# A change to a kernel

A Trainium2 kernel in Tile. Each change is traced through the code before it is run; then its result is given, and at the end why.

## The inputs

From the reference program:

~~~python
D_MODEL = 1024
BATCH = 1
SEQ = 1024
DEPTH = 1
GRID_W = 64
N_Q_HEADS = 16
N_KV_HEADS = 4
HEAD_DIM = 64
ROPE_THETA = 10000.0
Q_BLOCK = 128
SSD_EXPAND = 2
D_INNER = SSD_EXPAND * D_MODEL
SSD_HEAD_DIM = 64
N_SSD_HEADS = D_INNER // SSD_HEAD_DIM
N_SSD_GROUPS = 4
D_STATE = 128
D_CONV = 5
CHUNK = 128
D_FF = 4 * D_MODEL
EPS = 1e-6
ATTN_Q_DIM = N_Q_HEADS * HEAD_DIM
ATTN_KV_DIM = N_KV_HEADS * HEAD_DIM
CONV_DIM = D_INNER + 2 * N_SSD_GROUPS * D_STATE
D_IN_PROJ = ATTN_Q_DIM + 2 * ATTN_KV_DIM + CONV_DIM + D_INNER + 2 * N_SSD_HEADS + 2 * D_MODEL
kernel_name = "hybrid_gqa_ssd_griffin_merge_block"
_drawn_inputs = setup_inputs
def setup_inputs(seed: int = 0) -> dict:
    key = jax.random.key(seed)
    ks = jax.random.split(key, 20)
    f32 = jnp.float32
    L = DEPTH
    nrm = lambda k, shape, s: jax.random.normal(k, shape, f32) * s
    x = jax.random.normal(ks[0], (BATCH, SEQ, D_MODEL), f32)
    c = jax.random.normal(ks[1], (BATCH, D_MODEL), f32)
    w_ada = nrm(ks[2], (L, D_MODEL, 6 * D_MODEL), 0.5 * D_MODEL ** -0.5)
    b_ada = nrm(ks[3], (L, 6 * D_MODEL), 0.02)
    norm1_w = 1.0 + nrm(ks[4], (L, D_MODEL), 0.02)
    norm2_w = 1.0 + nrm(ks[5], (L, D_MODEL), 0.02)
    w_in = nrm(ks[6], (L, D_MODEL, D_IN_PROJ), D_MODEL ** -0.5)
    q_norm_w = 1.0 + nrm(ks[7], (L, HEAD_DIM), 0.02)
    k_norm_w = 1.0 + nrm(ks[8], (L, HEAD_DIM), 0.02)
    conv_w = nrm(ks[9], (L, D_CONV, CONV_DIM), D_CONV ** -0.5)
    conv_b = nrm(ks[10], (L, CONV_DIM), 0.02)
    A_log = jnp.log(jax.random.uniform(ks[11], (L, 2, N_SSD_HEADS), f32, 1.0, 16.0))
    dt0 = jnp.exp(jax.random.uniform(ks[12], (L, 2, N_SSD_HEADS), f32, np.log(1e-3), np.log(1e-1)))
    dt_bias = dt0 + jnp.log(-jnp.expm1(-dt0))
    ssd_D = 1.0 + nrm(ks[13], (L, N_SSD_HEADS), 0.02)
    ssd_norm_w = 1.0 + nrm(ks[14], (L, D_INNER), 0.02)
    w_attn_out = nrm(ks[15], (L, ATTN_Q_DIM, D_MODEL), ATTN_Q_DIM ** -0.5)
    w_ssd_out = nrm(ks[16], (L, D_INNER, D_MODEL), D_INNER ** -0.5)
    w_o = nrm(ks[17], (L, D_MODEL, D_MODEL), D_MODEL ** -0.5)
    w_mlp1 = nrm(ks[18], (L, D_MODEL, D_FF), D_MODEL ** -0.5)
    w_mlp2 = nrm(ks[19], (L, D_FF, D_MODEL), D_FF ** -0.5)
    return {"x": x, "c": c, "w_ada": w_ada, "b_ada": b_ada, "norm1_w": norm1_w, "norm2_w": norm2_w,
            "w_in": w_in, "q_norm_w": q_norm_w, "k_norm_w": k_norm_w, "conv_w": conv_w, "conv_b": conv_b,
            "A_log": A_log, "dt_bias": dt_bias, "ssd_D": ssd_D, "ssd_norm_w": ssd_norm_w,
            "w_attn_out": w_attn_out, "w_ssd_out": w_ssd_out, "w_o": w_o,
            "w_mlp1": w_mlp1, "w_mlp2": w_mlp2}
def setup_inputs(seed=0):
    import zlib
    import numpy as np
    out = dict(_drawn_inputs(seed))
    spreads = {}
    factors = {'norm1_w': 8.0,
     'norm2_w': 6.209,
     'q_norm_w': 8.0,
     'k_norm_w': 8.0,
     'conv_b': 27.682,
     'ssd_D': 64.0,
     'ssd_norm_w': 30.634}
    for name, (base, spread) in spreads.items():
        noise = np.random.default_rng([zlib.crc32(name.encode()), seed]).standard_normal(out[name].shape)
        drawn = base * np.exp(spread * noise) if base else spread * noise
        out[name] = __import__('jax').numpy.asarray(drawn.astype(out[name].dtype))
    for name, factor in factors.items():
        out[name] = (out[name] * factor).astype(out[name].dtype)
    return out
~~~

## The kernel

This version passes the check below. Parts that the changes do not touch are left out, as marked.

~~~python
from contextlib import ExitStack
import numpy as np
import concourse.bass as bass
import concourse.tile as tile
from concourse import mybir
from concourse._compat import with_exitstack
F32 = mybir.dt.float32
F32R = mybir.dt.float32r
BF16 = mybir.dt.bfloat16
AF = mybir.ActivationFunctionType
ALU = mybir.AluOpType
AX = mybir.AxisListType
PSUM = bass.MemoryType.PSUM
DRAM = bass.MemoryType.DRAM
P = 128
S = 1024
D = 1024
NT = S // P
KT = D // P
NH = 16
NKV = 4
HD = 64
DI = 2048
NSH = 32
NG = 4
DFF = 4096
EPS = 1e-6
OFF_K, OFF_V, OFF_X, OFF_B, OFF_C = 1024, 1280, 1536, 3584, 4096
OFF_Z, OFF_DT, OFF_G = 4608, 6656, 6720
QKV_N = 400
GATES_EARLY = 12
LEAD2 = 0
ZEARLY = 2
DT0, DTS = 12, 5
MSTEP = 2
L2 = 2
L0 = 18
HELD = 2
LOG = (1, 3)
# ... lines 40 to 45 stand in the diff
CACC = 3
PADS = 4
YC = 1.7
PSX = 4
SC0, SC1 = 26, 3.5
GATES = 16 - 2 * len(GPOS)
M3 = {mybir.EngineType.PE}
M2 = {mybir.EngineType.PE}
LEAD3 = 400
BIG = 1.5 * 2.0 ** 15
BAR = 1e30
def weave(tc, *streams, lead=0):
    st = [[g, float(total), 0.0, i] for i, (g, total) in enumerate(streams)]
    while st:
        for s in sorted(st, key=lambda e: e[2] / e[1]):
            try:
                if s[3] == 0 and lead:
                    with tc.high_priority(offset=lead):
                        cost = next(s[0])
                else:
                    cost = next(s[0])
            except StopIteration:
                st.remove(s)
                break
            if cost is not None:
                s[2] += cost
                break
# ... lines 73 to 78 left out
def block(ctx: ExitStack, tc: tile.TileContext, ia, out, upto=99, dbg=None):
    nc = tc.nc
    V, A, G, T = nc.vector, nc.scalar, nc.gpsimd, nc.tensor
    dma = nc.sync.dma_start
    adma = nc.scalar.dma_start
    x_in = ia["x"][0]
    w_ada, w_in = ia["w_ada"][0], ia["w_in"][0]
    w_ao, w_so, w_o = ia["w_attn_out"][0], ia["w_ssd_out"][0], ia["w_o"][0]
    w1, w2 = ia["w_mlp1"][0], ia["w_mlp2"][0]
    b_ada = ia["b_ada"][0]
    dp = ctx.enter_context(tc.tile_pool(name="dram", bufs=1, space=DRAM))
    def dram(name, shape):
        return dp.tile(shape, F32, name=name, tag=name)
    q1_d = [dram(f"q1_{h}", [P, S]) for h in range(NH)]
    k1_d = [dram(f"k1_{g}", [P, S]) for g in range(NKV)]
    k2_d = [dram(f"k2_{g}", [P, S]) for g in range(NKV)]
    v1_d = [dram(f"v1_{g}", [P, NT, P]) for g in range(NKV)]
# ... lines 96 to 107 left out
    g_d = [dram(f"g_{i}", [D]) for i in range(2)]
    r_d = [[dram(f"r_{p}_{b}", [P, 512]) for b in range(8)] for p in range(DFF // P // 2)]
    h12_d = [[dram(f"h12_{q}_{j}", [P, 512]) for j in range(KT // 2)] for q in range(2)]
    x1_d = [dram(f"x1_{t}", [P, D]) for t in range(NT)]
    cp = ctx.enter_context(tc.tile_pool(name="const", bufs=1))
    masks = cp.tile([P, 5, P], F32, name="masks")
    dma(masks[:, 0], ia["masks"][:, 0])
    ident, GT, LT, LE, GE = (masks[:, i, :] for i in range(5))
# ... lines 116 to 118 left out
    vecT = cp.tile([P, 104], F32, name="vecT")
    CB0, N1, N2, SN, BA = 0, 24, 32, 40, 56
    sc = cp.tile([P, 8], F32, name="sc")
    modc = cp.tile([P, 4, 8], F32, name="modc")
    s1 = cp.tile([P, 8], F32, name="s1")
# ... lines 124 to 129 left out
    def bc(ap, shape):
        return ap.to_broadcast(shape)
    def tt(e, o, a, b, op):
        e.tensor_tensor(out=o, in0=a, in1=b, op=op)
    def rstd(pool, y, ss, n, k, e=V):
        v = pool.tile([P, 64], F32, name="rs_v", tag="rs_v", bufs=2)[:, :k]
        t = pool.tile([P, 64], F32, name="rs_t", tag="rs_t", bufs=2)[:, :k]
        e.tensor_scalar(out=v, in0=ss, scalar1=1.0 / n, scalar2=EPS, op0=ALU.mult, op1=ALU.add)
        A.activation(y, v, AF.Abs_reciprocal_sqrt)
        tt(e, t, v, y, ALU.mult)
        tt(e, t, t, y, ALU.mult)
        e.tensor_scalar(out=t, in0=t, scalar1=-0.5, scalar2=1.5, op0=ALU.mult, op1=ALU.add)
        tt(e, y, y, t, ALU.mult)
    def split(hi, lo, src, e_hi=None, e_lo=None):
        (e_hi or A.copy)(hi, src)
        tt(e_lo or V, lo, src, hi.bitcast(F32), ALU.subtract)
# ... lines 146 to 149 left out
    def load_w(src, shape=(KT, P), e_lo=None):
        raw = wp.tile([P, *shape], F32, name="wraw", tag="wraw")
        dma(raw, src)
        hi = wp.tile([P, *shape], F32R, name="whi", tag="whi")
        lo = wp.tile([P, *shape], F32R, name="wlo", tag="wlo")
        split(hi, lo, raw, e_lo=e_lo)
        return hi, lo
    def w_cols(w, c0, k0=0):
        return w[k0 * P:(k0 + KT) * P, c0:c0 + P].rearrange("(k p) c -> p k c", p=P)
    def gemm_cm(ps_pool, tag, wsrcs, ahi, alo, evac, bufs=None, pair=False, then=None, e_lo=None):
# ... lines 160 to 166 left out
        for i, half in order:
            if half == 0 and i + 1 < n and i + 1 not in ws:
                ws[i + 1] = load_w(wsrcs[i + 1], e_lo=e_lo)
            hi, lo = ws[i]
            if 1:
                ps = ps_pool.tile([P, 512], F32, name=tag, tag=tag, bufs=bufs)
                for k in range(KT):
                    T.matmul(ps, hi[:, k], ahi[k][half], start=k == 0, stop=False)
                    T.matmul(ps, hi[:, k], alo[k][half], start=False, stop=False)
                    T.matmul(ps, lo[:, k], ahi[k][half], start=False, stop=k == KT - 1)
                    yield 0.65
                evac(i, half, ps)
    def mod_acc(pool, sl, bufs=3, mb=2):
        acc = pool.tile([P, D], F32, name="macc", tag="macc", bufs=mb)
        for k in range(KT):
            wt = pool.tile([P, D], F32, name="wada", tag="wada", bufs=bufs)
            dma(wt, w_ada[k * P:(k + 1) * P, sl * D:(sl + 1) * D])
            if k == 0:
                V.tensor_scalar(out=acc, in0=wt, scalar1=sc[:, 0:1], scalar2=None, op0=ALU.mult)
            else:
                V.scalar_tensor_tensor(out=acc, in0=wt, scalar=sc[:, k:k + 1], in1=acc, op0=ALU.mult, op1=ALU.add)
            yield 1
        return acc
    def mod_col(acc, sl, mi, ps):
        for j in range(8):
            T.matmul(ps[:, j:j + 1], acc[:, j * P:(j + 1) * P], ones[:, 0:1], start=True, stop=True)
        tt(V, modc[:, mi], ps[:, 0:8], vecT[:, BA + sl * 8:BA + sl * 8 + 8], ALU.add)
    def scale_col(dst, mi, n0):
        V.scalar_tensor_tensor(out=dst, in0=modc[:, mi], scalar=1.0, in1=vecT[:, n0:n0 + 8], op0=ALU.add, op1=ALU.mult)
    hhi, hlo = act_tiles("h", KT)
    tws = ExitStack()
    twp = tws.enter_context(tc.tile_pool(name="tw", bufs=1, side="right", reuse_waits="tile"))
    def load_tw(n, srcs, e_lo=None):
        raw = twp.tile([P, 2, 512], F32, name="traw", tag="traw", bufs=2)
        c0 = 0
        for src in srcs:
            w = src.shape[1]
            dma(raw[:, :, c0:c0 + w], src.rearrange("(k p) c -> p k c", p=P))
            c0 += w
        hi = twp.tile([P, 2, 512], F32R, name="twh", tag="twh", bufs=5)
        lo = twp.tile([P, 2, 512], F32R, name="twl", tag="twl", bufs=5)
        split(hi[:, :, :n], lo[:, :, :n], raw[:, :, :n], e_lo=e_lo)
        return hi, lo
    def qkv_loads(g, e_lo=None):
        return [lambda kh=kh: load_tw(QKV_N, [w_in[kh * 256:(kh + 1) * 256, o:o + n] for o, n in (
            (256 * g, 256), (OFF_K + 64 * g, 64), (OFF_V + 64 * g, 64), (OFF_DT + 16 * g, 16))], e_lo) for kh in range(4)]
    psqs = ExitStack()
# ... lines 214 to 322 stand in the diff
                T.matmul(o, hlo[k][half][:, sl], hi[:, k % 2, :n], start=False, stop=k == KT - 1)
                if k % 2:
                    yield 6 * n / 2400.0
            evac(t, o)
        return nxt
    def z_loads(g):
        return [lambda kh=kh: load_tw(512, [w_in[kh * 256:(kh + 1) * 256, OFF_Z + g * 512:OFF_Z + (g + 1) * 512]])
                for kh in range(4)]
    def z_evac(g):
        def evac(t, ps):
            zs = twp.tile([P, 512], F32, name="zst", tag="zst", bufs=2)
            A.activation(zs, ps, AF.Silu)
            adma(z_d[g][:, t], zs)
        return evac
    def mod_stream(pool, psum, part):
        for sl, mi, gt in ((3, 2, None), (4, 3, None), (2, None, g_d[0]), (5, None, g_d[1]))[2 * part:2 * part + 2]:
            acc = yield from mod_acc(pool, sl, bufs=2, mb=1)
            if gt is None:
                mod_col(acc, sl, mi, psum())
            else:
                row = pool.tile([1, D], F32, name="grow", tag="wada", bufs=2)
                dma(row, b_ada[sl * D:(sl + 1) * D].unsqueeze(0))
                for hf in range(2):
                    ns = slice(hf * 512, (hf + 1) * 512)
                    ps = psum()
                    T.matmul(ps[0:1], ones[:, 0:1], acc[:, ns], start=True, stop=True)
                    tt(V, row[:, ns], ps[0:1], row[:, ns], ALU.add)
                dma(gt.unsqueeze(0), row)
            yield 1
        if part == 0:
            scale_col(s2, 3, N2)
    with tc.tile_pool(name="p1", bufs=1, reuse_waits="tile") as p1, \
            tc.tile_pool(name="ps1", bufs=1, space=PSUM, reuse_waits="tile") as ps1:
        with tc.manual_schedule(engines={mybir.EngineType.SP}):
            rope = p1.tile([P, NT, 2, HD], F32, name="rope", tag="sq", bufs=1)
            dma(rope, ia["rope"].rearrange("(t p) a d -> p t a d", p=P))
            qkw = p1.tile([P, 2, HD], F32, name="qkw")
            dma(qkw[:, 0], ia["q_norm_w"][0].partition_broadcast(P))
            dma(qkw[:, 1], ia["k_norm_w"][0].partition_broadcast(P))
# ... lines 362 to 364 left out
            dma(dtb, ia["dt_bias"][0].rearrange("a h -> (a h)").partition_broadcast(P))
            dma(nA, ia["A_log"][0].rearrange("a h -> (a h)").partition_broadcast(P))
# ... lines 367 to 370 left out
        V.tensor_copy(identr, ident)
        tabs = []
        for i in range(2):
            tb = p1.tile([P, NT, 2, HD], F32, name=f"tab{i}")
            for a in range(2):
                tt(G, tb[:, :, a], rope[:, :, a], bc(qkw[:, i].unsqueeze(1), [P, NT, HD]), ALU.mult)
            tabs.append(tb)
        dtraw = p1.tile([P, NT, 64], F32, name="dtraw")
        def qkv_post(g, half, raw):
# ... lines 380 to 382 left out
            ss = p1.tile([P, 20], F32, name="qss", tag="qss", bufs=2)
            V.tensor_reduce(out=ss, in_=sq.rearrange("p t h d -> p (t h) d"), axis=AX.X, op=ALU.add)
            rs = p1.tile([P, 20], F32, name="qrs", tag="qrs", bufs=2)
            rstd(p1, rs, ss, HD, 20)
            qn = p1.tile([P, 4, 5, HD], F32, name="qn", tag="qn", bufs=1)
            tt(V, qn, raw[:, :, 0:320].rearrange("p t (h d) -> p t h d", h=5),
               bc(rs.rearrange("p (t h) -> p t h", t=4).unsqueeze(3), [P, 4, 5, HD]), ALU.mult)
            t1 = p1.tile([P, 4, 5, HD], F32, name="t1", tag="t1", bufs=1)
            for i, h0, h1 in ((0, 0, 4), (1, 4, 5)):
# ... lines 392 to 394 left out
                tt(G, qn[:, :, h0:h1], qn[:, :, h0:h1], bc(tab[:, :, 1].unsqueeze(2), [P, 4, n, HD]), ALU.mult)
# ... lines 396 to 405 left out
            def transposes(j):
                hs = slice(half * 512, (half + 1) * 512)
# ... lines 408 to 411 left out
                A.copy(st, ps.bitcast(F32))
                if j < 4:
                    adma(q1_d[4 * g + j][:, hs], st)
                else:
                    adma(k1_d[g][0:HD, hs], st[0:HD])
                    adma(k1_d[g][HD:P, hs], st[0:HD])
                    adma(k2_d[g][0:HD, hs], st[HD:P])
                    adma(k2_d[g][HD:P, hs], st[HD:P])
            return [lambda j=j: transposes(j) for j in range(5)]
        todo = []
        def run_todo(after):
            if todo and todo[0][0] <= after:
                todo.pop(0)[1]()
        clock = [0]
        def pump(gen):
            while True:
                try:
                    next(gen)
                except StopIteration as e:
                    return e.value
                clock[0] += 1
                run_todo(clock[0])
        for g in range(NKV):
            raws = {}
            def evac(t, ps):
                half = t // 4
                if t % 4 == 0:
                    raws[half] = p1.tile([P, 4, QKV_N], F32, name="qkvr", tag="qkvr", bufs=2)
                A.copy(raws[half][:, t % 4], ps)
                if t % 4 == 3:
# ... lines 442 to 448 stand in the diff
            z2 = p1.tile([P, NT, 64], F32, name="dz2", tag="qkvr", bufs=2)
            pp = p1.tile([P, NT, 64], F32, name="dpp", tag="t1", bufs=1)
            tt(V, u, dtraw, bc(dtb.unsqueeze(1), [P, NT, 64]), ALU.add)
            A.activation(z, u, AF.Abs)
            A.activation(z, z, AF.Exp, scale=-1.0)
            V.tensor_scalar(out=z2, in0=z, scalar1=2.0, scalar2=None, op0=ALU.add)
            V.reciprocal(z2, z2)
            tt(V, z, z, z2, ALU.mult)
            tt(V, z2, z, z, ALU.mult)
            V.tensor_scalar(out=pp, in0=z2, scalar1=1.0 / 15, scalar2=None, op0=ALU.mult)
            for n in (13, 11, 9, 7, 5, 3):
                V.scalar_tensor_tensor(out=pp, in0=pp, scalar=1.0 / n, in1=z2, op0=ALU.add, op1=ALU.mult)
            V.scalar_tensor_tensor(out=pp, in0=pp, scalar=1.0, in1=z, op0=ALU.add, op1=ALU.mult)
            V.tensor_scalar(out=u, in0=u, scalar1=0.0, scalar2=None, op0=ALU.max)
            V.scalar_tensor_tensor(out=dt, in0=pp, scalar=2.0, in1=u, op0=ALU.mult, op1=ALU.add)
            V.tensor_scalar(out=z, in0=dt, scalar1=1e-37, scalar2=None, op0=ALU.max)
            A.activation(u, z, AF.Ln)
            A.activation(pp, u, AF.Exp, scale=-1.0)
            tt(V, pp, pp, z, ALU.mult)
            V.scalar_tensor_tensor(out=u, in0=pp, scalar=-1.0, in1=u, op0=ALU.add, op1=ALU.add)
            A.activation(nA, nA, AF.Exp)
            V.tensor_scalar(out=nA, in0=nA, scalar1=-1.0, scalar2=None, op0=ALU.mult)
            a = p1.tile([P, NT, 64], F32, name="da", tag="qkvr", bufs=2)
            tt(V, a, dt, bc(nA.unsqueeze(1), [P, NT, 64]), ALU.mult)
            yield
            a2 = p1.tile([P, 2, NT, 64], F32, name="a2", tag="qs", bufs=2)
            V.tensor_scalar(out=a2[:, 0], in0=a, scalar1=BIG, scalar2=None, op0=ALU.add)
            V.tensor_scalar(out=a2[:, 0], in0=a2[:, 0], scalar1=-BIG, scalar2=None, op0=ALU.add)
            tt(V, a2[:, 1], a, a2[:, 0], ALU.subtract)
            for nm, m, h0 in (("ef", LE, 0), ("sf", GT, 0), ("cf", ones, 0), ("eb", GE, 32), ("sb", LT, 32), ("cb", ones, 32)):
                if nm in ("ef", "eb"):
                    d = int(nm == "eb")
                    cs = p1.tile([P, 2, 2, 256], F32R, name="cs", tag="t1", bufs=1)
                    for b in range(2):
                        ps = ps1.tile([P, 512], F32, name="psd", tag="psd", bufs=2)
                        T.matmul(ps[:, :256], m, a2[:, b, :, h0:h0 + 32], start=True, stop=True)
                        src = ps[:, :256].rearrange("p (c g h) -> p h c g", c=NT, h=4)
                        hv, lv = (cs[:, b, q].rearrange("p (h c g) -> p h c g", h=4, c=NT) for q in range(2))
                        split(hv, lv, src)
                    yield
                    for q in range(4):
# ... lines 490 to 494 left out
                        A.copy(st[:, 0], pt[:, :256].rearrange("p (b l) -> p b l", b=2))
                        A.activation(st[:, 1], pt[:, :256].rearrange("p (b l) -> p b l", b=2), AF.Copy, scale=-1.0)
                        adma(cr_d[d][q].rearrange("(b p) l -> p b l", p=P), st[:, 0])
                        adma(cn_d[d][5 * q:5 * q + 4].rearrange("(b h) r l -> (h r) b l", h=2), st[:, 1])
# ... lines 499 to 502 left out
                    for q in range(2):
# ... lines 504 to 507 left out
                        A.copy(st[:, 0], pt.bitcast(F32)[:, :256].rearrange("p (b l) -> p b l", b=2))
                        adma(cn_d[d][20 + 4 * q:24 + 4 * q].rearrange("(b h) r l -> (h r) b l", h=2), st[:, 0])
# ... lines 510 to 512 left out
                A.activation(dec[nm], ps[:, :256].rearrange("p (c h) -> p c h", c=NT), AF.Exp)
# ... lines 514 to 517 left out
        for g in range(ZEARLY):
            zgen = gemm_tm(psq, "psq", 4, 512, None, z_evac(g), z_loads(g + 1) if g + 1 < NG else None, first)
            while True:
                try:
                    next(zgen)
                except StopIteration as e:
                    first = e.value
# ... lines 525 to 528 left out
                if n >= DT0 and (n - DT0) % DTS == 0:
                    next(dts, None)
                if n % MSTEP == 0:
                    next(mods, None)
        drain(dts)
        drain(mods)
        while todo:
            todo.pop(0)[1]()
    if upto <= 1:
        return dict(dt=dt, dec=dec, q1_d=q1_d, k1_d=k1_d, k2_d=k2_d, v1_d=v1_d)
    wp = ctx.enter_context(tc.tile_pool(name="wp", bufs=2, reuse_waits="tile"))
    HK = KT // 2
# ... lines 541 to 546 left out
    def w1_op(src, e_hi=None, e_lo=None):
        hi, lo = op_slot()
        split(hi, lo, src, e_hi, e_lo)
        return hi, lo
    def z_run(g, w, todo, step):
        zgen = gemm_tm(psq, "psq", 4, 512, None, z_evac(g), z_loads(g + 1) if g + 1 < NG else None, w)
        n = 0
        while True:
            try:
                next(zgen)
            except StopIteration as e:
                return e.value
            n += 1
            if n % step == 0:
                next(todo, None)
    with tc.tile_pool(name="p1m", bufs=1, reuse_waits="tile") as p1m, tc.tile_pool(name="ps1m", bufs=1, space=PSUM) as ps1m:
        mods = mod_stream(p1m, lambda: ps1m.tile([P, 512], F32, name="psm", tag="psm", bufs=2), 1)
        def spaced():
            for n in range(99):
                yield
                next(mods, None)
                yield
        with tc.manual_schedule(engines={mybir.EngineType.PE}):
            first = z_run(2, first, spaced(), 1)
# ... lines 571 to 573 left out
    H11, H12, H21, H22 = ([(hhi[k + j][h], hlo[k + j][h]) for j in range(HK)] for k, h in ((0, 0), (0, 1), (HK, 0), (HK, 1)))
    U2, U3, U4 = ([tuple(stp.tile([P, 512], F32R, name=f"{n}{q}_{j}") for q in "hl") for j in range(HK)]
                  for n in ("u2", "u3", "u4"))
    with tc.tile_pool(name="p1b", bufs=1, reuse_waits="tile") as p1b:
        def diff(t, a, b):
            u = p1b.tile([P, 512], F32, name="df", tag="df", bufs=3)
            tt(G, t, a[0].bitcast(F32), b[0].bitcast(F32), ALU.subtract)
            tt(G, u, a[1].bitcast(F32), b[1].bitcast(F32), ALU.subtract)
            tt(G, t, t, u, ALU.add)
        def sums():
            for j in range(HK):
# ... lines 585 to 588 left out
                for q in range(2):
                    tt(G, t, t, H11[j][q].bitcast(F32), ALU.add)
                split(*U2[j], t)
                yield
                for q in range(2):
                    tt(G, t, t, H21[j][q].bitcast(F32), ALU.subtract)
# ... lines 595 to 597 left out
        z_run(3, first, todo, 2)
# ... lines 599 to 604 left out
    with tc.tile_pool(name="p2", bufs=1, reuse_waits="tile") as p2, \
# ... lines 606 to 608 left out
        def conv(i, pad):
            acc = accs.pop() if accs else acc_tile()
            A.activation(acc, pad[:, 0:S], AF.Identity, scale=cwT[:, i:i + 1], bias=vecT[:, CB0 + i:CB0 + i + 1])
            for k in range(1, 5):
                V.scalar_tensor_tensor(out=acc, in0=pad[:, k:k + S], scalar=cwT[:, 24 * k + i:24 * k + i + 1],
                                       in1=acc, op0=ALU.mult, op1=ALU.add)
            A.activation(acc, acc, AF.Silu)
            if i >= 20:
                adma(bc_d[i - 20][:, 1], acc)
                return
            if i >= 16:
                adma(bc_d[i - 16][:, 0], acc)
            late.append(lambda: to_tokens(i, acc))
        late = []
        def to_tokens(i, y):
            st = p2.tile([P, NT, P], F32, name="cst", tag="cst", bufs=2)
            for hf in range(2):
                pt = ps2.tile([P, 512], F32, name="pst", tag="pst", bufs=2)
                for c in range(4):
                    T.transpose(pt[:, c * P:(c + 1) * P], y[:, (hf * 4 + c) * P:(hf * 4 + c + 1) * P], ident)
                A.copy(st[:, hf * 4:hf * 4 + 4], pt.rearrange("p (c n) -> p c n", c=4))
            if i >= 16:
                adma(xb_d[i - 16][:, :, 512:640], st)
            else:
                adma(xb_d[i // 4][:, :, (i % 4) * P:(i % 4 + 1) * P], st)
# ... lines 634 to 637 left out
        def load_pair(p):
            cs = slice(pairs[p][2], pairs[p][2] + 2 * P)
            rs = []
            for h in range(2):
                t = p2_tile("r1", [P, HK, 2, P], 1) if h and p else wp.tile([P, HK, 2, P], F32, name="r0", tag="wraw")
                dma(t, w_in[h * HK * P:(h + 1) * HK * P, cs].rearrange("(k p) (a c) -> p k a c", p=P, c=P))
                rs.append(t)
            return rs
        def done(kind, i, pad):
            if kind == "conv":
                conv(i, pad)
            else:
                adma(gt_d[i], pad[:, 2:S + 2])
        def w_sum(a, b, op):
            t = p2_tile("ws", [P, HK, P], 4)
            tt(G, t, a, b, op)
# ... lines 654 to 661 left out
        def pad_tile():
            t = p2.tile([P, S + 4], F32, name="pad", tag="pad", bufs=PADS)
            G.memset(t[:, 0:2], 0.0)
            G.memset(t[:, S + 2:S + 4], 0.0)
            return t
        H0, H1 = slice(2, 514), slice(514, 1026)
# ... lines 668 to 674 left out
        def p2_tile(tag, shape, bufs):
            return pre[tag].pop() if pre[tag] else p2.tile(shape, F32, name=tag, tag=tag, bufs=bufs)
        def first_sum():
            for j in range(HK):
                tu = tus.pop() if tus else p2.tile([P, 2, 512], F32, name="u1", tag="cst", bufs=2)
                t, u = tu[:, 0], tu[:, 1]
                tt(V, t, H12[j][0].bitcast(F32), H11[j][0].bitcast(F32), ALU.subtract)
                tt(V, u, H12[j][1].bitcast(F32), H11[j][1].bitcast(F32), ALU.subtract)
                tt(V, t, t, u, ALU.add)
                split(*H12[j], t)
        for p, (kind, i0, _) in enumerate(pairs):
            r0, r1 = nxt
            a11, a21, a12, a22 = r0[:, :, 0], r0[:, :, 1], r1[:, :, 0], r1[:, :, 1]
            pa, pb = pad_tile(), pad_tile()
            def fifth():
                t = p2_tile("p5", [P, 512], 1)
                A.copy(t, product(w1_op(sm1, e_lo=G), H12))
# ... lines 692 to 699 left out
            A.copy(c1, product(w1_op(a11), H11))
            sm2 = w_sum(sm1, a11, ALU.subtract)
            tt(V, pa[:, H0], c1, product(w1_op(a12), H21), ALU.add)
            tt(V, pa[:, H1], c1, product(w1_op(sm2, e_lo=G), U2), ALU.add)
            if p == 0:
                first_sum()
            sm3 = w_sum(a11, a21, ALU.subtract)
            tt(V, pb[:, H1], pa[:, H1], product(w1_op(sm3, e_lo=G), U3), ALU.add)
            if late:
                late.pop(0)()
            tt(V, pb[:, H0], pb[:, H1], product(w1_op(a22), U4), ALU.subtract)
# ... lines 711 to 713 left out
            tt(G, pb[:, H1], pb[:, H1], p5, ALU.add)
            tt(G, pa[:, H1], pa[:, H1], p5, ALU.add)
            if late:
                late.pop(0)()
            sm4 = w_sum(a12, sm2, ALU.subtract)
            done(kind, i0 + 1, pb)
            tt(V, pa[:, H1], pa[:, H1], product(w1_op(sm4, e_lo=G), H22), ALU.add)
            done(kind, i0, pa)
        while late:
            late.pop(0)()
    sts.close()
    if upto <= 2:
        return dict( z_d=z_d, s2=s2, modc=modc)
    with tc.tile_pool(name="p3k", bufs=1, reuse_waits="tile") as p3k, \
            tc.tile_pool(name="p3", bufs=1, reuse_waits="tile") as p3, \
            tc.tile_pool(name="ps3", bufs=1, space=PSUM, reuse_waits="tile") as ps3:
        def gates_stream(pool, psp, i0, i1, bufs=2, e_lo=None):
            def evac(i, half, ps):
                st = pool.tile([P, 512], F32, name="ost", tag="ost", bufs=2)
                A.copy(st, ps)
                adma(gt_d[i0 + i][:, half * 512:(half + 1) * 512], st)
            yield from gemm_cm(psp, "psg", [w_cols(w_in, OFF_G + i * P) for i in range(i0, i1)], hhi, hlo, evac, bufs=bufs, e_lo=e_lo)
        def attn_stream():
            kv, qs = {}, {}
            def load_head(h):
                g = h // 4
                if h % 4 == 0:
                    k1, k2, v1 = (p3k.tile(shp, F32R, name=nm, tag=nm, bufs=2)
                                  for nm, shp in (("k1", [P, S]), ("k2", [P, S]), ("v1", [P, NT, P])))
# ... lines 743 to 751 left out
            def scores(u):
# ... lines 753 to 756 left out
                ts = slice(t * P, (t + 1) * P)
# ... lines 758 to 761 left out
                nm = p3.tile([P, 1], F32, name="nm", tag="nm", bufs=4)
                V.tensor_reduce(out=nm, in_=ps, axis=AX.X, op=ALU.max, negate=True)
                pfs[u] = p3.tile([P, S], F32, name="pf", tag="pf", bufs=2)
                A.activation(pfs[u], ps, AF.Exp, bias=nm, accum_out=zall[:, u:u + 1])
            def turn(u, hf):
# ... lines 767 to 772 left out
                for k in range(4):
                    T.transpose(pt[:, k], pf[:, (hf * 4 + k) * P:(hf * 4 + k + 1) * P], ident)
                js = slice(j * P, (j + 1) * P)
                split(phs[b, hf][:, :, js], pls[b, hf][:, :, js], pt)
            pvs, rzs, avs = {}, {}, {}
            def sums(h):
# ... lines 779 to 781 left out
                T.transpose(pz[0:NT, 0], zi, ident)
                zr = p3.tile([NT, P], F32, name="zr", tag="zr", bufs=1)
                A.copy(zr, pz[0:NT, 0])
                adma(rz_d[h].rearrange("(t p) -> t p", p=P), zr)
# ... lines 786 to 788 left out
            def divide(b):
                h, av, hs = b // 2, avs.pop(b), slice((b % 2) * 512, (b % 2 + 1) * 512)
                tt(G, av, av, rzs[h][:, hs], ALU.mult)
                dma(av_d[h // 2][(h % 2) * HD:(h % 2 + 1) * HD, hs], av)
            def values(b, hf):
# ... lines 794 to 797 left out
                pv, ph, pl = pvs[b], phs.pop((b, hf)), pls.pop((b, hf))
# ... lines 799 to 807 left out
                if hf == 1:
                    ax = p3.tile([HD, 512], F32, name="ax", tag="ax", bufs=1)
                    A.copy(ax, pv[HD:])
# ... lines 811 to 826 left out
            for u in range(NU + 4):
# ... lines 828 to 832 left out
                for hf in range(2):
# ... lines 834 to 836 left out
                    if hf == 0:
                        c = next(pvq, None)
# ... lines 839 to 850 left out
        with tc.manual_schedule(engines=M2):
            weave(tc, (attn_stream(), 128 * 2.72 + L0), (gates_stream(p3, ps3, 0, GATES_EARLY, 1, G), GATES_EARLY * 10.4), lead=LEAD2)
    if upto <= 3:
        return dict(gt_d=gt_d, av_d=av_d, rz_d=rz_d)
    def out_stream(ps_pool, tag, wsrcs, hi, lo, dst, pool, then, bufs=2):
        def evac(i, half, ps):
            st = pool.tile([P, 512], F32, name="ost", tag="ost", bufs=2)
            A.copy(st, ps)
            adma(dst[i][:, half * 512:(half + 1) * 512], st)
        yield from gemm_cm(ps_pool, tag, wsrcs, hi, lo, evac, bufs=bufs, pair=True, then=then)
    def load_g(pool, k0, hi, lo):
        for half in range(2):
            for k in range(KT):
                t = k0 + k
                w = vecT[:, SN + t:SN + t + 1]
                r = pool.tile([P, 512], F32, name="graw", tag="araw", bufs=3)
                dma(r, y_d[t // 4][:, t % 4, half * 512:(half + 1) * 512])
                A.activation(hi[k][half], r, AF.Copy, scale=w)
                V.scalar_tensor_tensor(out=lo[k][half], in0=r, scalar=w, in1=hi[k][half].bitcast(F32), op0=ALU.mult, op1=ALU.subtract)
    with tc.tile_pool(name="p4", bufs=1, reuse_waits="tile") as p4, \
# ... lines 871 to 873 left out
        pick = wp.tile([P, KT, P], F32, name="pick", tag="wraw")[0:28].rearrange("p (h a) l -> p h a l", h=4)
        dma(pick[0:20], ia["pick"])
        for q in range(2):
            dma(pick[20 + 4 * q:24 + 4 * q], ia["pick"][0:4])
        identr = p4.tile([P, P], F32R, name="identr")
        V.tensor_copy(identr, ident)
# ... lines 880 to 882 left out
        for i in range(2):
            for d in range(2):
                G.memset(cst[i][d].bitcast(F32), 0.0)
                G.memset(cmv[i][d].bitcast(F32), 0.0)
                V.tensor_copy(cmv[i][d][0:28], pick)
        Dbc = p4.tile([P, NSH], F32, name="Dbc")
        dma(Dbc, ia["ssd_D"][0].partition_broadcast(P))
        cnt = [0]
        def bwd_stream(g):
            hs = slice(8 * g, 8 * g + 8)
            prev = None
            for c in range(7, 0, -1):
# ... lines 895 to 898 left out
                tt(G, xd, xt, bc(dec["sb"][:, c, hs].unsqueeze(2), [P, 8, HD]), ALU.mult)
# ... lines 900 to 911 left out
        def scan_load(g, c):
            hs = slice(8 * g, 8 * g + 8)
# ... lines 914 to 922 left out
            r0 = c * 8 + 2 * g
            for d in range(2):
                dma(e["st"][d][0:28].bitcast(F32), cn_d[d][:, r0:r0 + 2])
                dma(e["mv"][d][4:20:5].bitcast(F32), cr_d[d].rearrange("q (h r) l -> q h r l", h=4)[:, :, r0:r0 + 2])
# ... lines 927 to 935 left out
            A.copy(e["cb"], ps[:, :P])
            if c < 7:
                e["xd"] = p4.tile([P, 8, HD], F32, name="xdf", tag="xd", bufs=3)
                tt(G, e["xd"], e["xt"], bc(dec["sf"][:, c, hs].unsqueeze(2), [P, 8, HD]), ALU.mult)
# ... lines 940 to 942 left out
        def scan_w(e, hh):
            ex = []
            for d in range(2):
# ... lines 946 to 948 left out
                ex.append(p4.tile([P, 4, P], F32, name="e", tag="e", bufs=3))
                A.activation(ex[d].rearrange("p h l -> p (h l)"), pd, AF.Exp)
            wh = p4.tile([P, 4, P], F32, name="w", tag="w", bufs=4)
            e["w"].append(wh)
            tt(V, wh, ex[0], ex[1], ALU.add)
            tt(V, wh, wh, bc(e["cb"].unsqueeze(1), [P, 4, P]), ALU.mult)
        def scan_off(e, prev, ed):
            c, hs = e["c"], e["hs"]
            if "u" not in e:
                e["u"] = p4.tile([P, 8, HD], F32, name="u", tag="u", bufs=2)
                tt(G, e["u"], e["xt"], bc(Dbc[:, hs].unsqueeze(2), [P, 8, HD]), ALU.mult)
# ... lines 960 to 965 left out
            tt(G, e["u"], e["u"], t, ALU.add)
# ... lines 967 to 980 left out
        def scan_y(e):
# ... lines 982 to 987 left out
            tt(G, e["u"], e["u"], e["sz"], ALU.mult)
            junk = p4.tile([P, 512], F32, name="sqj", tag="yo", bufs=2)
            A.activation(junk, e["u"], AF.Square, accum_out=ssq[:, c, g:g + 1])
        def scan_out(e):
            pt = ps4.tile([P, 512], F32, name="psm", tag="psx", bufs=PSX)
            for j in range(4):
                T.transpose(pt[:, j * P:(j + 1) * P], e["u"][:, j * P:(j + 1) * P], ident)
            gt = p4.tile([P, 4, P], F32, name="gts", tag="gts", bufs=2)
            A.copy(gt.rearrange("p j l -> p (j l)"), pt)
            adma(y_d[e["g"]][:, :, e["c"] * P:(e["c"] + 1) * P], gt)
        ahi, alo = act_tiles("a", KT)
        def load_a():
            for half in range(2):
                ns = slice(half * 512, (half + 1) * 512)
                for k in range(KT):
# ... lines 1003 to 1005 left out
        ghi, glo = act_tiles("g", KT)
        pipe = {"done": 0}
        def scan():
# ... lines 1009 to 1012 left out
            for g in range(NG):
                bw = bwd_stream(g + 1) if g + 1 < NG else iter(())
                for c in range(NT + (2 if g == NG - 1 else 0)):
# ... lines 1016 to 1039 left out
                    if next(bw, None):
                        yield 0.85
                    o, p = p, e
        def products():
            yield from gates_stream(p4, ps4, GATES_EARLY, GATES)
            yield from out_stream(ps4, "psg", [w_cols(w_ao, i * P) for i in range(KT)], ahi, alo, a_d, p4, load_a)
            while pipe["done"] < 16:
                yield None
            yield from out_stream(ps4, "psg", [w_cols(w_so, i * P) for i in range(KT - HELD)], ghi, glo, s_d, p4,
                                  lambda: load_g(p4, 0, ghi, glo))
        with tc.manual_schedule(engines=M3):
# ... lines 1051 to 1056 left out
    def half_tiles(pool, tag, name):
        t = [[[pool.tile([P, 512], F32R, name=f"{name}{p}_{k}_{h}", tag=tag, bufs=32) for p in ("h", "l")]
              for k in range(KT)] for h in range(2)]
        return [[[t[h][k][p] for h in range(2)] for k in range(KT)] for p in range(2)]
    def mrg_tiles(name):
        return [[[mp.tile([P, 512], F32R, name=f"{name}{p}_{k}_{h}", tag="mrg", bufs=32)
                  for h in range(2)] for k in range(KT)] for p in ("h", "l")]
# ... lines 1064 to 1066 left out
    def load_wo():
        raw = wop.tile([P, D], F32, name="woraw", tag="woraw", bufs=4)
        k = len(wo_raw)
        dma(raw, w_o[k * P:(k + 1) * P, :])
        wo_raw.append(raw)
    g2hi, g2lo = mrg_tiles("g2")
    with tc.tile_pool(name="p5", bufs=1, reuse_waits="tile") as p5, \
# ... lines 1074 to 1076 left out
        order = list(range(KT - HELD, KT)) + list(range(KT - HELD))
# ... lines 1078 to 1081 left out
        def norm_rows():
            for hf in range(2):
                ps = ps5.tile([P, 512], F32, name="psr", tag="psr", bufs=2)
                for c in range(4):
                    dg = p5.tile([P, P], F32, name="dg", tag="dg", bufs=2)
                    V.tensor_scalar(out=dg, in0=ident, scalar1=rs8[:, hf * 4 + c:hf * 4 + c + 1], scalar2=None, op0=ALU.mult)
                    T.matmul(ps[:, c * P:(c + 1) * P], ones, dg, start=True, stop=True)
                A.copy(rbc[:, hf * 512:(hf + 1) * 512], ps)
        def merge(i, half, ps):
            hs = slice(half * 512, (half + 1) * 512)
            ld = []
            for nm, src in (("e_a", a_d[i]), ("e_ga", gt_d[i]), ("e_gs", gt_d[8 + i]), ("e_s", s_d[i])):
                if nm == "e_s" and i in part:
                    break
                t = p5.tile([P, 512], F32, name=nm, tag=nm, bufs=2)
                dma(t, src[:, hs])
                ld.append(t)
# ... lines 1099 to 1101 left out
            tt(G, a, a, ga, ALU.mult)
            tt(G, gs, gs, rbc[:, hs], ALU.mult)
# ... lines 1104 to 1110 left out
        nxt = load_w(w_cols(w_so, jobs[0][0] * P, jobs[0][1] * KT))
        for n, (i, second) in enumerate(jobs):
            hi, lo = nxt
            if n + 1 < len(jobs):
                nxt = load_w(w_cols(w_so, jobs[n + 1][0] * P, jobs[n + 1][1] * KT))
            if n == 1:
                load_g(p5, KT, g2hi, g2lo)
                V.tensor_reduce(out=st8, in_=ssq, axis=AX.X, op=ALU.add)
                rstd(p5, rs8, st8, DI, 8)
# ... lines 1120 to 1124 left out
            for half in range(2):
                ps = part[i][half] if i in part else ps5.tile([P, 512], F32, name="psg", tag="psg", bufs=6)
                for k in range(KT):
                    T.matmul(ps, hi[:, k], ahi[k][half], start=k == 0 and (i not in part or not second), stop=False)
                    T.matmul(ps, hi[:, k], alo[k][half], start=False, stop=False)
                    T.matmul(ps, lo[:, k], ahi[k][half], start=False, stop=bool(second) and k == KT - 1)
# ... lines 1131 to 1141 left out
        ps = ps7.tile([P, 512], F32, name="pp", tag=tag, bufs=4)
# ... lines 1143 to 1156 left out
    with tc.tile_pool(name="p6", bufs=1, reuse_waits="tile") as p6:
# ... lines 1158 to 1165 left out
        def turned(hf, k):
            ps = ps7.tile([P, 512], F32, name="pst", tag="ps1", bufs=4)
            for j in range(4):
                T.transpose(ps[:, j * P:(j + 1) * P], x1[hf * 4 + j][:, k * P:(k + 1) * P], ident)
            return ps
        def modulated(f, ps, k):
            A.activation(f, ps, AF.Identity, scale=s2[:, k:k + 1], bias=modc[:, 2, k:k + 1])
        for t in range(NT):
            th, sl = t // 4, slice((t % 4) * P, (t % 4 + 1) * P)
# ... lines 1175 to 1205 left out
        hp = hps.enter_context(tc.tile_pool(name="hp", bufs=1, side="right", reuse_waits="tile"))
# ... lines 1207 to 1212 left out
        for j in range(HK):
            fa, fb = tmp("fa"), tmp("fb")
# ... lines 1215 to 1230 left out
    with tc.tile_pool(name="p7", bufs=1, reuse_waits="tile") as p7:
# ... lines 1232 to 1259 left out
        def load_raw(p):
            cs = slice(2 * p * P, (2 * p + 2) * P)
            r0 = wp.tile([P, HK, 2, P], F32, name="r0", tag="wraw")
# ... lines 1263 to 1270 left out
        NR = NP // KR
        B11_, B12_, SY, B21_, B22_ = range(5)
        src = {B11_: (0, 0), B12_: (0, 1), B21_: (1, 0), B22_: (1, 1)}
# ... lines 1274 to 1300 left out
                        slots[nm][k] = act_tile("sl")
# ... lines 1302 to 1364 left out
        for p in range(NP):
            if p + 1 < NP:
                raws[p + 1] = load_raw(p + 1)
            r0, r1 = raws.pop(p)
# ... lines 1369 to 1381 left out
                    slots[f] = [act_tile("sl") for k in range(KR)]
# ... lines 1383 to 1420 left out
        slots[b] = [act_tile("sl") for k in range(KR)]
# ... lines 1422 to 1425 left out
    with tc.tile_pool(name="p8", bufs=1, reuse_waits="tile") as p8:
        acc = {}
        for i, p in enumerate(ORDER):
            for t in range(4):
                acc[p, t] = p8.tile([P, 512], F32, name="ac", tag="ac", bufs=4) if i == 6 else hp.tile([P, 512], F32, name="ac", tag="ops", bufs=24)
# ... lines 1431 to 1434 left out
        def mm(ps, t, a, b, start, stop):
            sl = slice(t * P, (t + 1) * P)
# ... lines 1437 to 1485 left out
        first = (NR - 1) % 2
# ... lines 1487 to 1528 left out
def kernel(**inputs):
# ... lines 1530 to 1532 left out
    arrays, ia = {}, {}
    for name, a in {**{n: np.ascontiguousarray(inputs[n]) for n in _INS}, **constants()}.items():
        arrays[f"in_{name}_dram"] = a
        ia[name] = nc.dram_tensor(f"in_{name}_dram", a.shape, mybir.dt.from_np(a.dtype), kind="ExternalInput").ap()
# ... lines 1537 to 1541 left out
~~~

## The check

Each version is built for the chip and then run in the instruction-level simulator with its race detector on. The run must end, and the outputs must be finite and agree with the reference within bounds. A version can fail by a data race, a semaphore race, a deadlock, NaN or inf, wrong values, a read of memory that it has not written, or a refusal by the build. The simulator fills memory that was never written with NaN and refuses most reads of bytes that still belong to an earlier tile. Tile gives a tile its slot at its first write; tiles of one tag take their slots in the order in which the code first writes them, while other ready work may be reordered; a deadlock over slots is found when the kernel is built.

## Change 1, to the kernel above

~~~diff
--- before.py
+++ after.py
@@ -40,6 +40,7 @@
 NPRE = 5
 GPOS = (13,)
 KR = 4
+XK = 3
 RING = 16
 LA = 3
 LA0 = 2
@@ -214,109 +215,115 @@
     psq = psqs.enter_context(tc.tile_pool(name="psq", bufs=1, space=PSUM, side="right", reuse_waits="tile"))
     with tc.tile_pool(name="p0", bufs=1) as p0, tc.tile_pool(name="ps0", bufs=1, space=PSUM) as ps0:
         rows = p0.tile([120, P], F32, name="rows1")
-        rows2 = p0.tile([104, P], F32, name="rows2")
         crow = p0.tile([8, P], F32, name="crow")
         dma(crow, ia["c"][0].rearrange("(t p) -> t p", p=P))
+        vrows = []
+        for r0, nm in ((BA, "b_ada"), (N1, "norm1_w"), (CB0, "conv_b"), (N2, "norm2_w"), (SN, "ssd_norm_w")):
+            src = ia[nm][0].rearrange("(t p) -> t p", p=P)
+            vr = p0.tile([src.shape[0], P], F32, name=f"rows_{nm}")
+            adma(vr, src)
+            vrows.append((r0, vr))
         ps = ps0.tile([P, 512], F32, name="psv", tag="psv", bufs=2)
         T.transpose(ps[:, :8], crow, ident[:8, :8])
         A.activation(sc, ps[:, :8], AF.Silu)
-        def load_rows():
-            for r0, nm in ((BA, "b_ada"), (N1, "norm1_w"), (CB0, "conv_b"), (N2, "norm2_w"), (SN, "ssd_norm_w")):
-                src = ia[nm][0].rearrange("(t p) -> t p", p=P)
-                dma(rows2[r0:r0 + src.shape[0], :], src)
+        def vectors():
             ps = ps0.tile([P, 512], F32, name="psv", tag="psv", bufs=2)
-            T.transpose(ps[:, :104], rows2, ident[:104, :104])
+            for r0, vr in vrows:
+                n = vr.shape[0]
+                T.transpose(ps[:, r0:r0 + n], vr, ident[:n, :n])
             V.tensor_copy(vecT, ps[:, :104])
-        xs, xT = {}, {}
+        xs, ada, w0 = {}, {}, []
         ss = p0.tile([P, 8], F32, name="ss")
         rs = p0.tile([P, 8], F32, name="rs")
         def x_load(t):
-            xs[t] = p0.tile([P, D], F32, name="xs", tag="xs", bufs=4)
+            xs[t] = p0.tile([P, D], F32, name="xs", tag="xs", bufs=8)
             dma(xs[t], x_in[t * P:(t + 1) * P, :])
             junk = p0.tile([P, D], BF16, name="junk", tag="junk", bufs=1)
             A.activation(junk, xs[t], AF.Square, accum_out=ss[:, t:t + 1])
         def x_unit(half):
             h4 = slice(half * 4, half * 4 + 4)
-            rstd(p0, rs[:, h4], ss[:, h4], D, 4, G)
+            rstd(p0, rs[:, h4], ss[:, h4], D, 4)
             for t in range(half * 4, half * 4 + 4):
-                if half and t % 2:
+                if t % 2:
                     V.tensor_scalar(out=xs[t], in0=xs[t], scalar1=rs[:, t:t + 1], scalar2=None, op0=ALU.mult)
                 else:
                     A.activation(xs[t], xs[t], AF.Copy, scale=rs[:, t:t + 1])
-        def x_turn(half, k):
+        def x_mod(half, k):
             ps = ps0.tile([P, 512], F32, name="pst", tag="pst", bufs=2)
             for t in range(4):
                 T.transpose(ps[:, t * P:(t + 1) * P], xs[half * 4 + t][:, k * P:(k + 1) * P], ident)
-            return ps
-        def x_mod(half, turned):
+            hi, lo = hhi[k][half], hlo[k][half]
+            A.activation(hi, ps, AF.Identity, scale=s1[:, k:k + 1], bias=modc[:, 0, k:k + 1])
+            f = p0.tile([P, 512], F32, name="xf", tag="xf", bufs=4)
+            V.tensor_scalar(out=f, in0=ps, scalar1=s1[:, k:k + 1], scalar2=modc[:, 0, k:k + 1], op0=ALU.mult, op1=ALU.add)
+            late.append((G if half and k % 4 in LOG else V, lo, f, hi.bitcast(F32), ALU.subtract))
+            while len(late) > 1:
+                tt(*late.pop(0))
+        def ada_load(k):
+            ada[k] = p0.tile([P, 2, KT, P], F32, name="wada", tag="wada", bufs=3)
+            for j in range(2):
+                dma(ada[k][:, j], w_ada[:, j * D + k * P:j * D + (k + 1) * P].rearrange("(r p) c -> p r c", p=P))
+        def ada_mod(k):
+            w = ada.pop(k)
+            ps = ps0.tile([P, 512], F32, name="psv", tag="psv", bufs=2)
+            for j in range(2):
+                for r in range(KT):
+                    T.matmul(ps[:, j:j + 1], w[:, j, r], sc[:, r:r + 1], start=r == 0, stop=r == KT - 1)
+            tt(V, modc[:, 0:2, k], ps[:, 0:2], vecT[:, BA + k:BA + k + 9:8], ALU.add)
+            V.scalar_tensor_tensor(out=s1[:, k:k + 1], in0=modc[:, 1, k:k + 1], scalar=1.0, in1=vecT[:, N1 + k:N1 + k + 1],
+                                   op0=ALU.add, op1=ALU.mult)
+        late = []
+        first_ps = [psq.tile([P, 512], F32, name="psq", tag="psq", bufs=4) for t in range(4)]
+        with tc.manual_schedule(engines={mybir.EngineType.SP, mybir.EngineType.DVE}):
+            loads = qkv_loads(0, G)
+            for t in range(4):
+                x_load(t)
+            ada_load(0)
+            vectors()
+            w0.append(loads[0]())
+            x_unit(0)
+            ada_load(1)
+            ada_load(2)
+            w0.append(loads[1]())
             for k in range(KT):
-                src = turned(k)
-                hi, lo = hhi[k][half], hlo[k][half]
-                A.activation(hi, src, AF.Identity, scale=s1[:, k:k + 1], bias=modc[:, 0, k:k + 1])
-                if k % 2 == 0:
-                    fb = p0.tile([P, D], F32, name="xf", tag="macc", bufs=2)
-                f = fb[:, (k % 2) * 512:(k % 2 + 1) * 512]
-                V.tensor_scalar(out=f, in0=src, scalar1=s1[:, k:k + 1], scalar2=modc[:, 0, k:k + 1], op0=ALU.mult, op1=ALU.add)
-                late.append((G if k % 4 in LOG else V, lo, f, hi.bitcast(F32), ALU.subtract))
-                while len(late) > 1:
-                    tt(*late.pop(0))
-            tt(*late.pop(0))
-        late = []
-        def mod1(sl, between=None):
-            g = mod_acc(p0, sl, bufs=7)
-            n = 0
-            try:
-                while True:
-                    next(g)
-                    n += 1
-                    if between:
-                        between(n)
-            except StopIteration as e:
-                return e.value
-        def mod2(acc, mi, sl):
-            ps = ps0.tile([P, 512], F32, name="psv", tag="psv", bufs=2)
-            mod_col(acc, sl, mi, ps)
-        with tc.manual_schedule(engines={mybir.EngineType.SP, mybir.EngineType.DVE}):
-            def first_half(n):
-                if n <= 4:
-                    x_load(n - 1)
-                if n == 4:
-                    x_unit(0)
-                    for k in range(KT):
-                        xT[k] = p0.tile([P, 512], F32, name="xT", tag="xT", bufs=8)
-                        A.copy(xT[k], x_turn(0, k))
-                if n == 6:
-                    load_rows()
-            scale = mod1(1, first_half)
-            shift = mod1(0)
-            mod2(scale, 1, 1)
-            scale_col(s1, 1, N1)
-            mod2(shift, 0, 0)
-            loads = qkv_loads(0, G)
-            first = [f() for f in loads[:2]]
-            for t in range(4, 8):
-                x_load(t)
-            first += [f() for f in loads[2:]]
-            x_mod(0, lambda k: xT[k])
+                if k + 3 < KT:
+                    if k == XK:
+                        for t in range(4, 8):
+                            x_load(t)
+                    ada_load(k + 3)
+                    if (k + 3) % 2 == 0:
+                        w0.append(loads[(k + 3) // 2]())
+                ada_mod(k)
+                x_mod(0, k)
+                hi, lo = w0[k // 2]
+                for t in range(4):
+                    o, sl = first_ps[t][:, :QKV_N], slice(t * P, (t + 1) * P)
+                    T.matmul(o, hhi[k][0][:, sl], hi[:, k % 2, :QKV_N], start=k == 0, stop=False)
+                    T.matmul(o, hhi[k][0][:, sl], lo[:, k % 2, :QKV_N], start=False, stop=False)
+                    T.matmul(o, hlo[k][0][:, sl], hi[:, k % 2, :QKV_N], start=False, stop=k == KT - 1)
+                if k == KT - 2:
+                    x_unit(1)
             dma(masks[:, 1:5], ia["masks"][:, 1:5])
             dma(rows, ia["conv_w"][0].rearrange("k (t p) -> (k t) p", p=P))
-            x_unit(1)
-            x_mod(1, lambda k: x_turn(1, k))
+            for k in range(KT):
+                x_mod(1, k)
+            tt(*late.pop(0))
+            first = w0
         ps = ps0.tile([P, 512], F32, name="psv", tag="psv", bufs=2)
         T.transpose(ps[:, :120], rows, ident[:120, :120])
         V.tensor_copy(cwT, ps[:, :120])
     if upto <= 0:
         return dict(hhi=hhi, hlo=hlo, s1=s1)
-    def gemm_tm(psp, tag, bufs, n, loads, evac, nxt_loads, first=None):
+    def gemm_tm(psp, tag, bufs, n, loads, evac, nxt_loads, first=None, made=()):
         w = first or [f() for f in loads]
         nxt = []
         for t in range(NT):
             if t >= 4 and nxt_loads:
                 nxt.append(nxt_loads[t - 4]())
             half, sl = t // 4, slice((t % 4) * P, (t % 4 + 1) * P)
-            ps = psp.tile([P, 512], F32, name=tag, tag=tag, bufs=bufs)
+            ps = made[t] if t < len(made) else psp.tile([P, 512], F32, name=tag, tag=tag, bufs=bufs)
             o = ps[:, :n]
-            for k in range(KT):
+            for k in range(KT if t >= len(made) else 0):
                 hi, lo = w[k // 2]
                 T.matmul(o, hhi[k][half][:, sl], hi[:, k % 2, :n], start=k == 0, stop=False)
                 T.matmul(o, hhi[k][half][:, sl], lo[:, k % 2, :n], start=False, stop=False)
@@ -442,7 +449,7 @@
                     for j, f in enumerate(qkv_post(g, half, raws[half])):
                         todo.append((clock[0] + 21 + 2 * j, f))
             first = pump(gemm_tm(psq, "psq", 4, QKV_N, qkv_loads(g), evac,
-                                 qkv_loads(g + 1) if g + 1 < NKV else z_loads(0), first))
+                                 qkv_loads(g + 1) if g + 1 < NKV else z_loads(0), first, () if g else first_ps))
         def dt_stream():
             u = p1.tile([P, NT, 64], F32, name="du", tag="sq", bufs=1)
             z = p1.tile([P, NT, 64], F32, name="dz", tag="qn", bufs=1)
~~~

### Trace

**Step 1. Hunks in order.**
- Hunk 1 adds `XK = 3`, a loop index.
- Hunk 2, vectors: `rows2` becomes five tiles `rows_*`, loaded with `adma`. Each is transposed into its own columns of a `psv` bank and copied to `vecT`.
- Hunk 2, x: `xs` goes to 8 slots, `xT` is gone, `rstd` moves from G to V, and `x_mod` transposes inside. Tag `xf` has 4 slots.
- Hunk 2, modulation: `mod_acc`/`mod_col` for slices 0 and 1 become `ada_load` (tag `wada`, [P,2,8,128], 3 slots) and `ada_mod` (matmuls into columns 0 and 1 of `psv`).
- Hunk 2, main loop: projections for token tiles 0 to 3 are accumulated into `first_ps` (4 `psq` banks) in the same loop over k.
- Hunk 2, `gemm_tm`: gains `made`; tiles t < 4 skip allocation and matmuls.
- Hunk 3 passes `first_ps` for g = 0.

**Step 2. vecT columns.** Are all 104 written? conv_b has 3072/128 = 24 rows at 0, N1 has 8 at 24, N2 has 8 at 32, SN has 16 at 40 and BA has 48 at 56, ending at 104. `T.transpose(ps[:, r0:r0 + n], vr, ident[:n, :n])` takes [n,128] to [128,n]. Each operand starts at partition 0, and the masks DMA writes `ident` early. `V.tensor_copy(vecT, ps[:, :104])` therefore reads only written columns.

**Step 3. ada_mod arithmetic.** `w[:, j, r]` holds w_ada[r·128+p, j·1024+k·128+c], and `sc[:, r:r+1]` holds silu(c[r·128+p]). Summing over p and r gives mod[j·1024+k·128+c], which is the layout of `modc[:, j, k]`. The bias slice `BA + k:BA + k + 9:8` has two entries: 56 and 64 for k = 0, 63 and 71 for k = 7. These are slices 0 and 1. `s1` is (1 + modc[1])·N1, as in `scale_col`.

Two groups share one bank. Does the second group's `start` harm the first? The Trainium skill's PSUM page says `first_mm` clears bits and not data, over the bank. In code order, j = 0 runs its eight matmuls to the end before j = 1 starts, so the finished column keeps its data. Whether the scheduler could interleave the two groups is not shown in the printed lines, so no fault is claimed.

**Step 4. Slots of `wada` with SP in code order.** Before the loop, `ada_load(0)`, `(1)` and `(2)` fill three slots. At k = 0, `ada_load(3)` stands before `ada_mod(0)`. Can SP block for ever? The DMA waits for the release of tile 0, whose readers are the 16 matmuls of `ada_mod(0)`. Those need tile 0 (an earlier DMA), `sc` (fed by `crow`, an earlier DMA) and a `psv` slot. PE is not in the manual set, and nothing in that chain needs a later SP instruction. At k = 3, x loads 4 to 7 take fresh slots (8 of them) and do not wait on earlier tiles; then `ada_load(6)` waits on `ada_mod(3)`, whose inputs were loaded at k = 0. At k = 4, `ada_load(7)` is the last. No cycle.

**Step 5. Weights and space.** `w0` takes `loads[0]` and `loads[1]` before the loop, `loads[2]` at k = 1 and `loads[3]` at k = 3. The reads `w0[k // 2]` for k = 0, 4, 6 use entries 0, 2, 3, each appended by then. `twh`/`twl` have 5 slots for 4 tiles. p0's tags were about 70 KiB (xs 16, junk 2, wada 28, macc 8, xT 16) and become about 66 KiB (xs 32, junk 2, wada 24, xf 8), plus 2 KiB more of row tiles, so the pool shrinks. PSUM holds psq 4 + psv 2 + pst 2 = 8 banks, which fits.

**Step 6. Order on DVE.** `x_unit(0)` needs x loads 0 to 3, and `x_unit(1)` at k = 6 needs loads 4 to 7, issued at k = 3. `junk` has one slot, with only ACT writes. `rstd` on V alternates with an ACT operation whose input is the preceding V output. No V operation waits on a V operation written later. The `xf` slots: the tile of k + 4 reuses the tile of k, whose reader (the subtraction) is emitted during `x_mod` of k + 1. That closes.

**Step 7. Who writes `hlo[k][0]` before the new matmuls read it?** The writer is the deferred subtraction. In `x_mod`:

`late.append((G if half and k % 4 in LOG else V, lo, f, hi.bitcast(F32), ALU.subtract))`
`while len(late) > 1: tt(*late.pop(0))`

Trip k = 0: `late` starts empty; after the append its length is 1, the `while` does nothing and no instruction writes `hlo[0][0]`. Control returns to the loop, which at once issues

`T.matmul(o, hlo[k][0][:, sl], hi[:, k % 2, :QKV_N], start=False, stop=k == KT - 1)`

for t = 0 to 3. These read `hlo[0][0]`. The only writer so far under that name is a tuple in a Python list.

Trip k = 1: the append makes length 2; the pop emits the subtraction for `hlo[0][0]`, after its four readers. Entry 1 stays queued, and the matmuls of k = 1 read `hlo[1][0]` unwritten.

Trip k = 4: the same, with entry 3 popped and `hlo[4][0]` read.

Trip k = 7: entry 6 is popped and `hlo[7][0]` is read. Its subtraction appears only in `x_mod(1, 0)` of the second loop.

So all 32 reads precede their writers in code order, with a lag of one trip. Could Tile repair that? Dependencies follow the order in which instructions are traced: a read traced first gets a write-after-read edge to the later subtraction, which forces the read ahead. No schedule can put the write first.

The removed code drained the list (`tt(*late.pop(0))` at the end of `x_mod`) before any projection matmul existed. The new drain stands after the half 1 loop, too late for half 0.

**Step 8. How that read shows up.** `act_tiles` is left out, but `hhi, hlo = act_tiles("h", KT)` stands just before this phase, and no printed line writes `hlo` earlier. The bytes are then never written, or the tile has no slot yet, since a slot comes with the first write. The simulator fills such bytes with NaN and the check refuses the read. If the build objects to a read of a tile with no slot, it would be over the same access.

**Step 9. Remaining places.** `hhi[k][0]` is written by `A.activation(hi, ps, ...)` before its matmul, in code order. In `gemm_tm`, `made[t]` for t < 4 goes straight to `evac`; for t = 4 to 7 new `psq` tiles wait for those evacuations. The four `first_ps` groups are in separate banks, so their interleaved `start` flags cannot touch each other. The clock in `pump` advances less for g = 0, which only shifts when `todo` entries run. No further fault.

**Step 10. Weighing.** The unwritten low halves in step 7 are certain on every schedule and met at the first k. Nothing else examined fails. The likeliest report is a read of never-written memory; less likely is a build refusal or a stall over a tile with no slot, and NaN in the output if the read were tolerated.

Verdict before the run: it reads memory that it has not written, or goes out of bounds (chance of passing: 4 in 100).

### Result

The version read memory that it had not written, or went out of bounds.

~~~text
RuntimeError: Attempt to read data for sbuf tensor hl_0_0_363 (id: 38) accessed memory that's uninitialized
~~~

## Trying a fix

Step 7 found this fault. The uninitialized SBUF tensor `hl_0_0_363` (id: 38) is likely `hlo[0][0]`, named in the left-out `act_tiles`; its subtraction still sits in `late`. The repair must emit each half 0 subtraction before that trip's matmuls.

~~~diff
--- before.py
+++ after.py
@@ -296,4 +296,5 @@
                 ada_mod(k)
                 x_mod(0, k)
+                tt(*late.pop(0))
                 hi, lo = w0[k // 2]
                 for t in range(4):
~~~

Each half 0 trip leaves one entry in `late`, and the new pop writes `hlo[k][0]` before its four readers. Half 1 starts with an empty list, and the existing final pop still finds entry 7. On DVE the subtraction waits only for `f` and for the activation of `hi`, both emitted earlier, so no cycle arises. No tile is added. The remaining risk is a hidden fault in the two `ada_mod` groups of one bank, in slots, or in accuracy. Chance of passing: 83 in 100.

The patched version passed the check.

The run confirms that draining `late` in each half 0 trip is enough for this check; the patched version was not run on a chip. The patch cures the fault, since each `hlo[k][0]` is now written before its four readers. It gives up the one-trip delay of the half 0 subtractions on DVE and keeps the fused loop. That the message's tensor is `hlo[0][0]` rests on the left-out `act_tiles`.

## Why change 1 failed

The deciding rule is Tile's: dependencies follow traced order, so a read traced first cannot be held back for a later write.

By the code a chip would be harmed too: the matmuls would add products of stale SBUF bytes to the first four token tiles (not run).

The trace in hindsight. Step 7 decided it, by tracing the length of `late` and counting the reads ahead of their writers. Recounted and holding: 104 vector columns in step 2, and in step 5 66 KiB against 70 KiB for the listed tags and 8 PSUM banks.

Step 8 rested on the left-out `act_tiles`. Steps 8 and 10 left open a build refusal, and step 10 also a stall over a tile without a slot; the message settles that the program was built and the simulator refused the read.

Step 3 left open whether the two column groups of `ada_mod` could interleave. The patched version keeps those lines and passes, which settles it for the simulated schedule only. No second fault showed.

To carry over. When a consumer is moved into a loop whose producer is emitted through a deferred list, run the list's length by hand for the first and last trip, and check that each entry, those left for the final drain included, is popped before the first read of what it writes is traced.
